# A change to a kernel

A Trainium2 kernel in raw Bass. Each change is traced through the code before it is run; then its result is given, and at the end why.

## The inputs

From the reference program:

~~~python
D_MODEL = 1024
BATCH = 1
SEQ = 256
DEPTH = 1
HEAD_DIM = 64
D_MIX = D_MODEL
MOBA_HEADS = (D_MIX // 2) // HEAD_DIM
NSA_HEADS = (D_MIX // 2) // HEAD_DIM
NSA_KV_GROUPS = 2
MOBA_BLOCK = 256
MOBA_TOPK = 3
MOBA_QCHUNK = 32
NSA_CMP_LEN = 32
NSA_CMP_STRIDE = 16
NSA_CMP_HIDDEN = 256
NSA_SLC_BLOCK = 64
NSA_SLC_TOPN = 16
NSA_WINDOW = 512
NSA_QCHUNK = 64
NSA_N_GATES = 3
REL_BUCKETS = 32
REL_MAX_EXACT = REL_BUCKETS // 2
REL_MAX_DIST = 128
N_BIAS_HEADS = MOBA_HEADS + NSA_HEADS
D_FF = 2816
RMS_EPS = 1e-6
PROJ_SIZES = (MOBA_HEADS * HEAD_DIM,) * 3 + (NSA_HEADS * HEAD_DIM,) + (NSA_KV_GROUPS * HEAD_DIM,) * 6 + (NSA_HEADS * NSA_N_GATES,)
D_IN_PROJ = sum(PROJ_SIZES)
PROJ_SPLITS = tuple(int(s) for s in np.cumsum(PROJ_SIZES)[:-1])
DEPTH_2 = 2
CHUNK = 64
N_MEM = 256
MIX_WIDTH = (D_MODEL * 3) // 4
N_MIX_HEADS = MIX_WIDTH // HEAD_DIM
MEM_WIDTH = D_MODEL - MIX_WIDTH
N_MEM_HEADS = MEM_WIDTH // HEAD_DIM
DECAY_LORA = 64
AAA_LORA = 64
GATE_LORA = 128
def setup_inputs(seed=0):
    out = dict(first_inputs(seed))
    for name, value in second_inputs(seed + 1).items():
        if name != "x":
            out[name + "_2"] = value
    return out
def setup_inputs(seed=0):
    import zlib
    import numpy as np
    out = dict(_drawn_inputs(seed))
    spreads = {}
    factors = {'norm_mix': 2.929,
     'cmp_pos_k': 4.331,
     'norm_ffn2': 2.804,
     'rwkv_w_up_2': 8.0,
     'rwkv_k_k_2': 4.895,
     'rwkv_k_a_2': 2.915,
     'rwkv_lnx_g_2': 8.0,
     'rwkv_lnx_b_2': 8.0}
    for name, (base, spread) in spreads.items():
        noise = np.random.default_rng([zlib.crc32(name.encode()), seed]).standard_normal(out[name].shape)
        drawn = base * np.exp(spread * noise) if base else spread * noise
        out[name] = __import__('jax').numpy.asarray(drawn.astype(out[name].dtype))
    for name, factor in factors.items():
        out[name] = (out[name] * factor).astype(out[name].dtype)
    return out
~~~

## The kernel

This version passes the check below. Parts that the changes do not touch are left out, as marked.

~~~python
import math
from contextlib import ExitStack
import numpy as np
import concourse.bass as bass
from concourse import mybir
F32 = mybir.dt.float32
F32R = mybir.dt.float32r
ALU = mybir.AluOpType
ACT = mybir.ActivationFunctionType
AX = mybir.AxisListType
NT = 256
DM = 1024
# ... lines 13 to 61 left out
    def inc(self, *event, by=1):
        self.n += by
        assert self.count.setdefault(event, self.n) == self.n, event
        return self.sem, by
    def after(self, *event):
        return self, event
# ... lines 68 to 70 left out
    def wait_ge(self, signal, event):
        if not self.real:
            return
        value = signal.count[event]
        if self.passed.get(id(signal), 0) < value:
            self.passed[id(signal)] = value
            self.e.wait_ge(signal.sem, value)
# ... lines 78 to 82 left out
def tiles_and_signals(nc, ctx, k):
# ... lines 84 to 122 left out
    k.s_ea, k.s_ev = sig("ea"), sig("ev")
    k.s_pe, k.s_po = sig("pe"), sig("po")
    k.s_dv, k.s_ac = sig("dv"), sig("ac")
    k.s_as, k.s_am, k.s_ax, k.s_at, k.s_cv, k.s_cc, k.s_ap = (
# ... lines 127 to 143 left out
def hi_to(k, act, last):
    while act.hi <= min(last, NU - 1):
        u = act.hi
        act.hi += 1
        if KINDS[u]:
# ... lines 149 to 152 left out
            act.e.activation(k.whi[n % NHI][:, :], k.raw[raw_slot(u)][:, :], ACT.Copy).then_inc(*k.s_hi.inc(u))
# ... lines 154 to 188 left out
def turn_scalar(k, act, t, used, quarters=QUARTERS, banks=(4, 5, 6, 7)):
    if used is not None:
        act.wait_ge(*k.s_used.after(used))
    for n, (a, g) in enumerate(quarters):
        pv, oh, _ = turned(k, banks[n], a, g)
        act.wait_ge(*k.s_tr.after(t, a, g))
        act.e.activation(oh, pv, ACT.Copy).then_inc(*k.s_xh.inc(t, a, g))
# ... lines 196 to 209 left out
class Rms:
    def __init__(self, k, t, scale, sums, gain, free=None):
        self.k, self.t, self.scale, self.sums, self.gain, self.free = k, t, scale, sums, gain, free
    def add_vector(self, dve, a, h):
# ... lines 214 to 216 left out
        dve.e.scalar_tensor_tensor(out=xs, in0=k.P[2 * a + h][:, :], scalar=self.scale(a), in1=xs, op0=ALU.mult,
# ... lines 218 to 240 left out
class LayerNorm:
    def __init__(self, k, t, scale, sums, gain):
        self.k, self.t, self.scale, self.sums, self.gain = k, t, scale, sums, gain
# ... lines 244 to 250 left out
    def rest_vector(self, dve, a):
# ... lines 252 to 262 left out
        dve.e.tensor_scalar(sm[:, 10 + a:11 + a], sm[:, 4 + a:5 + a], 1.0 / DM, 1e-5 / self.scale ** 2, ALU.mult,
# ... lines 264 to 339 left out
def lead_scalar(k, act, t, u, n, cross, scale=1.0):
    act.wait_ge(*k.s_used.after(u))
    for s in range(2):
        _, low = lead_parts(k, n, s)
        act.e.activation(cross[:, s, :].rearrange("p (a t) -> p a t", a=2), low, ACT.Copy,
                         scale=scale).then_inc(*k.s_tb.inc(t, n, s))
def lead_vector(k, dve, t, n, cross, out, scale=1.0):
    for s in range(2):
        own, _ = lead_parts(k, n, s)
        dve.wait_ge(*k.s_tb.after(t, n, s))
        dve.e.scalar_tensor_tensor(out=out[:, s, :].rearrange("p (a t) -> p a t", a=2), in0=own, scalar=scale,
# ... lines 351 to 364 left out
def scale_pool(k, pool, t, scale, turn, after):
    pool.wait_ge(*after)
    for a in range(2):
        pool.wait_ge(*k.s_tr.after(turn, a, 1))
        pool.e.tensor_scalar(k.x[:, a, :], k.x[:, a, :], ALPHA / scale, None, ALU.mult).then_inc(*k.s_al.inc(t, a))
# ... lines 370 to 419 left out
def wide_scalar(k, act, event, b, cross, scale=1.0):
    act.e.activation(cross.rearrange("p (a t) -> p a t", a=2), wide_parts(k, b)[1], ACT.Copy,
                     scale=scale).then_inc(*k.s_tb.inc(*event))
def wide_vector(k, dve, event, b, cross, out, scale=1.0):
    dve.wait_ge(*k.s_tb.after(*event))
    dve.e.scalar_tensor_tensor(out=out.rearrange("p (a t) -> p a t", a=2), in0=wide_parts(k, b)[0], scalar=scale,
# ... lines 426 to 491 left out
def first_pair_scalar(k, act, t, U):
# ... lines 493 to 498 left out
    for f in range(2):
        act.wait_ge(*k.s_hf.after(t, f))
        hh, _ = hidden(k, f)
        act.e.activation(hh, k.HF[:, f, :].rearrange("p (a t) -> p a t", a=2), ACT.Copy).then_inc(*k.s_hh.inc(t, f))
# ... lines 503 to 515 left out
def ffn_scalar(k, act, t, U, filler=None):
    if t == "f1":
        first_pair_scalar(k, act, t, U)
    for n, (kind, f) in enumerate(ORDER[t]):
# ... lines 520 to 524 left out
        if kind == "g":
# ... lines 526 to 542 left out
            act.e.activation(hh, k.HF[:, f % 2, :].rearrange("p (a t) -> p a t", a=2), ACT.Copy).then_inc(*k.s_hh.inc(t, f))
# ... lines 544 to 624 left out
class Attention:
# ... lines 626 to 632 left out
    def scores_tensor(self, pe, i, need):
        k, h, b = self.k, self.heads[i], self.rs[i % len(self.rs)]
        if i >= len(self.rs):
            pe.wait_ge(*(k.s_am if self.biased else k.s_ax).after(self.name, i - len(self.rs)))
# ... lines 637 to 671 left out
    def vector(self, dve, i):
        k, name, nl = self.k, self.name, len(self.L)
        mx = k.MX
        if i < self.n:
# ... lines 676 to 689 left out
            dve.e.tensor_scalar(mx[:, q + 2:q + 4], mx[:, q:q + 2], -1.0, None, ALU.mult).then_inc(*k.s_am.inc(name, i))
# ... lines 691 to 697 left out
    def scalar(self, act, i):
        k, name, nl = self.k, self.name, len(self.L)
        if i < self.n:
            h, r, q = self.heads[i], i % nl, 4 * (i % 4)
            act.wait_ge(*k.s_am.after(name, i))
            if i >= nl:
                act.wait_ge(*k.s_at.after(name, i - nl))
            for a in range(2):
# ... lines 706 to 708 left out
                last = act.e.activation(self.Pr[r][:, o:o + w], src[:, o:o + w], ACT.Exp, bias=k.MX[:, q + 2 + a:q + 3 + a],
                                        scale=1.0, accum_out=k.DEN[:, d:d + 1])
            last.then_inc(*k.s_ax.inc(name, i))
        if 1 <= i <= self.n and (i - 1) % 3 == 0:
# ... lines 713 to 717 left out
            act.e.activation(self.Pt[r][:, 0:w], k.P[self.rp[j % len(self.rp)]][:, 0:w],
                             ACT.Copy).then_inc(*k.s_cc.inc(name, j))
PAIRS = ((1, 0), (1, 1), (2, 0), (2, 1), (1, 2), (1, 3), (2, 2), (2, 3), (0, 0), (0, 1), (0, 2), (0, 3))
PAIR_COLS = ((0, 128), (128, 256))
def mixer_tiles(k):
# ... lines 723 to 754 left out
    k.MX, k.DEN, k.GT = k.sm[:, 32:48], k.sm[:, 48:112], k.sm[:, 112:160]
# ... lines 756 to 768 left out
def pair_scores_tensor(k, pe, i):
    which, p = PAIRS[i]
    if i:
        pe.wait_ge(*k.s_am.after("mixer", i - 1, 1))
# ... lines 773 to 779 left out
def pair_maxima_vector(k, dve, i):
# ... lines 781 to 784 left out
    for x in range(2):
        q, bias = 8 * (i % 2) + 4 * x, k.BIAS[:, (8 if which else 0) + 2 * p + x, :]
        for a, (o, w) in enumerate(PAIR_COLS):
            dve.e.tensor_tensor_reduce(k.PL[2 * (i % 2) + x][:, o:o + w], k.P[2 + x][:, o:o + w], bias[:, 256 - w:256], 1.0,
                                       -3e38, ALU.add, ALU.max, k.MX[:, q + a:q + a + 1]).then_inc(
                                           *k.s_dv.inc("mixer", "max", i, x, a))
        dve.wait_ge(*k.s_dv.after("mixer", "max", i, x, 1))
        dve.e.tensor_scalar(k.MX[:, q + 2:q + 4], k.MX[:, q:q + 2], -1.0, None, ALU.mult).then_inc(*k.s_am.inc("mixer", i, x))
def pair_exp_scalar(k, act, i):
    for x in range(2):
        t, q, d = k.PL[2 * (i % 2) + x], 8 * (i % 2) + 4 * x, pair_slot(i) + 2 * x
        act.wait_ge(*k.s_am.after("mixer", i, x))
        for a, (o, w) in enumerate(PAIR_COLS):
            last = act.e.activation(t[:, o:o + w], t[:, o:o + w], ACT.Exp, bias=k.MX[:, q + 2 + a:q + 3 + a], scale=1.0,
# ... lines 799 to 829 left out
def pair_copy_scalar(k, act, i):
# ... lines 831 to 833 left out
    act.e.activation(k.PT[0], k.P[4][:, 0:384], ACT.Copy).then_inc(*k.s_c0.inc("mixer", i))
# ... lines 835 to 851 left out
def pairs_high_scalar(k, act, lot):
    b, j = PAIR_LOTS[lot]
    act.e.activation(k.xt[:, j:j + 2, :, 0, :], pairs_to_tiles(k, b), ACT.Copy).then_inc(*k.s_xh.inc("mixer", lot))
# ... lines 855 to 867 left out
def bias_scalar(k, act, j):
    if j == 8:
        act.wait_ge(*k.s_hank.after(1))
        for a in range(2):
            c = 159 - 128 * a
            act.e.activation(k.CB[:, :, a, :], k.HANK[:, :, c:c + 225:16], ACT.Copy).then_inc(*k.s_ea.inc("cb", a))
# ... lines 874 to 917 left out
def cmp_tensor(k, pe, step):
# ... lines 919 to 929 left out
    if step == 1:
        pe.wait_ge(*k.s_ev.after("vc"))
        pe.wait_ge(*k.s_am.after("mixer", 5, 1))
# ... lines 933 to 986 left out
def cmp_scalar(k, act, step):
# ... lines 988 to 990 left out
    if step in CT_STEPS:
        q = CT_STEPS.index(step)
        act.wait_ge(*k.s_pe.after("ct", q))
        act.e.activation(k.CT[0:15, q * 512:(q + 1) * 512], k.P[5][0:15, :], ACT.Copy).then_inc(*k.s_ea.inc("ct", q))
# ... lines 995 to 1004 left out
def mixer_between_tensor(k, pe, i, half):
# ... lines 1006 to 1036 left out
    if i == 12:
        pe.wait_ge(*k.s_am.after("mixer", 11, 1))
# ... lines 1039 to 1094 left out
def mixer_scalar(k, act):
    U, P = U_MIX, k.P
    def head_cols_out(u, b, t, scale, n):
        act.wait_ge(*k.s_used.after(u))
        act.e.activation(t, to_tiles(k, b), ACT.Copy, scale=scale).then_inc(*k.s_ea.inc("qk", n))
# ... lines 1100 to 1107 left out
    for i in range(13):
# ... lines 1109 to 1137 left out
        if i == 8:
            for a in range(2):
                act.wait_ge(*k.s_used.after(U + 15))
                act.e.activation(k.VA[:, a, :], P[a][:, :], ACT.Copy).then_inc(*k.s_ea.inc("va", a))
# ... lines 1142 to 1248 left out
def mem_scalar(k, act, norm):
# ... lines 1250 to 1255 left out
    for a in range(2):
        act.wait_ge(*k.s_used.after(U_MEM))
        act.e.activation(k.MV[:, a, :], k.P[a][:, 0:256], ACT.Copy).then_inc(*k.s_ea.inc("mv", a))
# ... lines 1259 to 1261 left out
    act.e.activation(k.MK, k.P[2][:, :].rearrange("p (j m) -> p j m", j=2), ACT.Copy).then_inc(*k.s_ea.inc("mk"))
# ... lines 1263 to 1302 left out
def rwkv_tiles(k):
# ... lines 1304 to 1316 left out
    k.recall, k.rpr = mem_heads(k, k.MQ), k.raw[U_BORROWED % NRAW][:, 1536:2048]
# ... lines 1318 to 1339 left out
def shifted_scalar(k, act, n):
# ... lines 1341 to 1348 left out
    for s in range(2):
        z = first + s
        act.e.activation(dst[:, z - base, :], projected(k, n, s), ACT.Copy,
                         scale=k.OM[:, z:z + 1]).then_inc(*k.s_ea.inc("z", z))
# ... lines 1353 to 1412 left out
def low_rank_scalar(k, act, n):
# ... lines 1414 to 1423 left out
    for j in (2 * n, 2 * n + 1):
        act.wait_ge(*k.s_ea.after("a", j))
        act.e.activation(k.TP[:, j, :], k.A[:, j, :], ACT.Identity, bias=k.OKA[:, j:j + 1],
                         scale=k.vc[:, V_KA + j:V_KA + j + 1]).then_inc(*k.s_ea.inc("scaled", j))
def decayed_scalar(k, act, j):
    act.wait_ge(*k.s_ev.after("k", j))
    act.e.activation(k.TP[:, j, :], k.Cc[:, j, :], ACT.Exp, scale=DECAY).then_inc(*k.s_ea.inc("tp", j))
    act.wait_ge(*k.s_ea.after("tp", j))
    act.wait_ge(*k.s_po.after("before", j))
    act.e.activation(k.Cc[:, j, :], k.Cc[:, j, :], ACT.Exp, scale=-DECAY).then_inc(*k.s_ea.inc("decay", j))
    act.e.activation(k.LD[:, j, :], k.LD[:, j, :], ACT.Exp, scale=-DECAY).then_inc(*k.s_ea.inc("before", j))
def rwkv_inputs_scalar(k, act):
    U = U_RWKV
    def squares(j):
        act.wait_ge(*k.s_ev.after("z", 6 + j))
        act.e.activation(k.SQ[:, j, :], k.K[:, j, :], ACT.Square,
                         scale=k.vc[:, V_KK + j:V_KK + j + 1]).then_inc(*k.s_ea.inc("sq", j))
# ... lines 1441 to 1461 left out
    act.e.activation(k.DGK, k.LT[:, 1, :], ACT.Copy).then_inc(*k.s_ea.inc("dgk"))
# ... lines 1463 to 1469 left out
    act.e.activation(k.MQ, to_tiles(k, QUERY_BANK), ACT.Copy, scale=0.125).then_inc(*k.s_ea.inc("mq"))
# ... lines 1471 to 1539 left out
        pool.e.tensor_tensor(k.LD[:, j, :], k.Cc[:, j, :], k.LD[:, j, :], ALU.subtract).then_inc(*k.s_po.inc("before", j))
# ... lines 1541 to 1553 left out
def by_tokens_tensor(k, pe, name, src, need, banks, after, through=None):
# ... lines 1555 to 1564 left out
def by_tokens_scalar(k, act, name, dst, banks):
    for n in (0, 2):
        act.wait_ge(*k.s_pe.after("turn", name, n))
        act.e.activation(dst[:, n // 2, 0:512], k.P[banks[n]][:, :], ACT.Copy).then_inc(*k.s_ea.inc("turn", name, n))
# ... lines 1569 to 1604 left out
        src, banks = (k.A, k.K)[m // 3], PRODUCT_BANKS[m % 3]
        if m == 0:
            pe.wait_ge(*k.s_ea.after("mq"))
        if m == 1:
            pe.wait_ge(*k.s_ev.after("bonus", 2))
        if m == 2:
            for n in (0, 2):
                pe.wait_ge(*k.s_ea.after("turn", "v", n))
        if m >= 3:
            pe.wait_ge(*k.s_ev.after("product", m - 3))
        for i in range(4):
            q, j = divmod(4 * (m % 3) + i, 6)
            for hb, p in QUADRANTS:
                c, o = 2 * q + p, 64 * hb
                d = P[banks[hb]][64 * p:64 * p + 64, i * 128:(i + 1) * 128].rearrange("p (s t) -> p s t", s=2)
                last = mm(pe, d, src[o:o + 64, j, c * 64:(c + 1) * 64], k.KR[o:o + 64, j, c, :, :])
        last.then_inc(*k.s_pe.inc("product", m))
        if m == 2:
            pe.wait_ge(*k.s_ev.after("turn", "v", 3))
            gates_tensor(k, pe, 0)
            pe.wait_ge(*k.s_ev.after("turn", "v", 1))
            gates_tensor(k, pe, 1)
        if m == 3:
            pe.wait_ge(*k.s_ea.after("gates", 0))
            gates_tensor(k, pe, 2)
    by_tokens_tensor(k, pe, "k", k.K, [], K_BANKS, [[k.s_ea.after("gates", 2)], [k.s_ea.after("gates", 1)],
                                                    [k.s_ev.after("product", 3)], []])
    by_tokens_tensor(k, pe, "b", k.A, [], B_BANKS, [[k.s_ev.after("product", 4)], [], [k.s_ev.after("product", 5)], []])
def rwkv_products_scalar(k, act):
    by_tokens_scalar(k, act, "v", k.Vt, V_BANKS)
    for n, after in ((0, 1), (2, 2), (1, 2)):
        act.wait_ge(*k.s_pe.after("gates", after))
        act.e.activation(k.GT2[:, 2 * n:2 * n + 2, :], to_tiles(k, GATE_BANKS[n]), ACT.Copy).then_inc(*k.s_ea.inc("gates", n))
    act.wait_ge(*k.s_pe.after("product", 5))
    by_tokens_scalar(k, act, "k", k.Kt, K_BANKS)
    by_tokens_scalar(k, act, "b", k.Bt, B_BANKS)
def rwkv_products_vector(k, dve):
    by_tokens_vector(k, dve, "v", k.Vt, V_BANKS)
    dve.wait_ge(*k.s_ea.after("dgk"))
    for j in range(6):
        dve.wait_ge(*k.s_po.after("wl", j))
    m0 = k.cs[:, C_MLT:C_MLT + 64].unsqueeze(1).to_broadcast([128, 4, 64])
    m1 = k.cs[:, C_MLE:C_MLE + 64].unsqueeze(1).to_broadcast([128, 4, 64])
    for m in range(6):
        d0, d1 = ((k.AT, k.RBT), (k.CTm, k.RKT))[m // 3]
        parts = [(slice(8 * (m % 3) + hb, 8 * (m % 3) + 8, 2),
                  k.P[PRODUCT_BANKS[m % 3][hb]][:, :].rearrange("p (h s t) -> p h s t", h=4, s=2)) for hb in range(2)]
        dve.wait_ge(*k.s_pe.after("product", m))
        for at, pv in parts:
            last = dve.e.tensor_tensor(d0[:, at, :], pv[:, :, 0, :], m0, ALU.mult)
        last.then_inc(*k.s_ev.inc("strict", m))
        for at, pv in parts:
            last = dve.e.tensor_tensor(d1[:, at, :], pv[:, :, 1, :], m1, ALU.mult)
        last.then_inc(*k.s_ev.inc("product", m))
    by_tokens_vector(k, dve, "k", k.Kt, K_BANKS)
    by_tokens_vector(k, dve, "b", k.Bt, B_BANKS)
RECALL_BANKS = 6, 7
def recall_scores_tensor(k, pe, h):
    q, key, P = k.recall[h]["q"], k.recall[h]["k"], k.P[RECALL_BANKS[0]]
    pe.wait_ge(*(k.s_ax.after("recall", h - 1) if h else k.s_ea.after("cv", 2)))
    pe.wait_ge(*k.s_ea.after("mq"))
    for a in range(2):
        last = mm(pe, P[:, a * 256:(a + 1) * 256], q[:, a * 128:(a + 1) * 128], key)
    last.then_inc(*k.s_as.inc("recall", h))
def recall_turn_tensor(k, pe, h):
    if h:
        pe.wait_ge(*k.s_ev.after("memo", h - 1))
    pe.wait_ge(*k.s_ax.after("recall", h))
    for j in range(0, 512, 128):
        last = tr(k, pe, k.P[RECALL_BANKS[1]][:, j:j + 128], k.rpr[:, j:j + 128])
    last.then_inc(*k.s_at.inc("recall", h))
def recall_sums_tensor(k, pe, h):
    pe.wait_ge(*k.s_cc.after("recall", h))
    for a in range(2):
        for s in range(2):
            o = a * 256 + s * 128
            last = mm(pe, k.P[RECALL_BANKS[1]][:, a * 64:(a + 1) * 64], k.rpr[:, o:o + 128], k.recall[h]["v"](s), s == 0, s == 1)
    last.then_inc(*k.s_ap.inc("recall", h))
def recall_maxima_vector(k, dve, h):
    m = k.MX[:, 4 * h:4 * h + 4]
# ... lines 1685 to 1693 stand in the diff
    e = act.e.activation(k.rpr[:, a * 256:(a + 1) * 256], k.P[RECALL_BANKS[0]][:, a * 256:(a + 1) * 256], ACT.Exp,
                         bias=k.MX[:, 4 * h + 2 + a:4 * h + 3 + a], scale=1.0, accum_out=k.DEN[:, 2 * h + a:2 * h + a + 1])
    if a:
        e.then_inc(*k.s_ax.inc("recall", h))
def recall_copy_scalar(k, act, h):
    act.wait_ge(*k.s_at.after("recall", h))
    act.e.activation(k.rpr, k.P[RECALL_BANKS[1]][:, :], ACT.Copy).then_inc(*k.s_cc.inc("recall", h))
def recall_normed_vector(k, dve, h):
    d = k.DEN[:, 2 * h:2 * h + 2]
    dve.wait_ge(*k.s_ax.after("recall", h))
    dve.e.reciprocal(d, d).then_inc(*k.s_dv.inc("rd", "recall", h))
    dve.wait_ge(*k.s_dv.after("rd", "recall", h))
    dve.wait_ge(*k.s_ap.after("recall", h))
    dve.wait_ge(*k.s_as.after("recall", h | 1))
    dve.e.tensor_tensor(k.rmemo[:, h // 2, :, 64 * (h % 2):64 * (h % 2) + 64], k.P[RECALL_BANKS[1]][:, 0:128].rearrange("p (a d) -> p a d", a=2),
                        d.unsqueeze(2).to_broadcast([128, 2, 64]), ALU.mult).then_inc(*k.s_ev.inc("memo", h))
def memo_tensor(k, pe):
    pe.wait_ge(*k.s_ev.after("memo", 3))
    for a in range(2):
        for i in range(2):
            last = tr(k, pe, k.P[MEMO_BANK][:, (2 * a + i) * 128:(2 * a + i) * 128 + 128], k.rmemo[:, i, a, :])
    last.then_inc(*k.s_tr.inc("memo"))
def memo_turned(k):
    return k.P[MEMO_BANK][:, :].rearrange("p (a i t) -> p i a t", a=2, i=2)
def memo_scalar(k, act):
    act.wait_ge(*k.s_tr.after("memo"))
    act.e.activation(k.xt[:, 6:8, :, 0, :], memo_turned(k), ACT.Copy).then_inc(*k.s_xh.inc("memo"))
def memo_vector(k, dve):
    dve.wait_ge(*k.s_xh.after("memo"))
    dve.e.tensor_tensor(k.xt[:, 6:8, :, 1, :], memo_turned(k), k.xt[:, 6:8, :, 0, :].bitcast(F32),
                        ALU.subtract).then_inc(*k.s_xl.inc("memo"))
INV_BANKS = ((0, 1), (2, 3))
TURN_BANKS = 4, 5
VALUE_BANKS, KEY_BANKS = (6, 7, 6), (6, 4, 5)
def part(t, s, e):
    return t[:, 12 * s + 6 * e:12 * s + 6 * e + 6, :]
def crossed(t, s, e, p):
    return t[64 * (p ^ e):64 * (p ^ e) + 64, 12 * s + 6 * e:12 * s + 6 * e + 6, :]
def alternate(t, s, e):
    return t[:, 12 * s + e:12 * s + 12:2, :]
def inverse_x(k, l, s, e):
    return k.s_ev.after("x", l, s, e) if l else k.s_ev.after("x", 0, s)
def cross_products(k, pe, s, l, r, turned_in):
    for j in range(6):
        for p, e in ((0, 0), (1, 0), (0, 1), (1, 1)):
            own, turned_ = 12 * s + 2 * j + e, 12 * s + 6 * e + j
            n, src, dst = (turned_, p ^ e, p) if turned_in else (own, p, p ^ e)
            last = mm(pe, k.P[INV_BANKS[s][e]][64 * dst:64 * dst + 64, j * 64:(j + 1) * 64], l[64 * src:64 * src + 64, n, :],
                      r[64 * src:64 * src + 64, n, :])
    return last
def values_tensor(k, pe, g):
    P = k.P[VALUE_BANKS[g]]
    pe.wait_ge(*(k.s_ea.after("turn", "b", 0), k.s_ev.after("turn", "b", 1), k.s_ea.after("cv", 0))[g])
    for i in range(8):
        q, h = divmod(8 * g + i, 12)
        for o in (0, 64):
            last = mm(pe, P[o:o + 64, i * 64:(i + 1) * 64], k.CTm[o:o + 64, 8 * g + i, :], head_cols(k.Vt[o:o + 64, q, :], h))
    last.then_inc(*k.s_pe.inc("cv", g))
def values_scalar(k, act, g):
    act.wait_ge(*k.s_pe.after("cv", g))
    act.e.activation(k.CV[:, GROUPS[g], :], eight(VALUE_BANKS[g], k), ACT.Copy, scale=-1.0).then_inc(*k.s_ea.inc("cv", g))
def keys_tensor(k, pe, g):
    pe.wait_ge(*(k.s_ax.after("recall", 3), k.s_ea.after("xt", 4, 0), k.s_ea.after("xt", 4, 1))[g])
    for i in range(4):
        a, j = divmod(4 * g + i, 6)
        last = tr(k, pe, k.P[KEY_BANKS[g]][:, i * 128:(i + 1) * 128], k.KR[:, j, 2 * a:2 * a + 2, 0, :].rearrange("p c t -> p (c t)"))
    last.then_inc(*k.s_pe.inc("kk", g))
def reading_keys_scalar(k, act, g):
    act.wait_ge(*k.s_pe.after("kk", g))
    act.e.activation(k.S[5][:, 512 * g:512 * g + 512], k.P[KEY_BANKS[g]][:, :], ACT.Copy).then_inc(*k.s_ea.inc("kk", g))
def rwkv_inverse_tensor(k, pe):
    def level(l, s):
        for e in range(2):
            pe.wait_ge(*inverse_x(k, l - 1, s, e))
        pe.wait_ge(*k.s_po.after("am", l, s))
        cross_products(k, pe, s, k.AM, k.X, False).then_inc(*k.s_pe.inc("t", l, s))
    def update(l, s):
        for e in range(2):
            pe.wait_ge(*(k.s_ea if l < 5 else k.s_ev).after("t", l, s, e))
        pe.wait_ge(*k.s_ev.after("xt", l - 1, s, 0))
        pe.wait_ge(*k.s_ea.after("xt", l - 1, s))
# ... lines 1775 to 1886 left out
def rwkv_inverse_scalar(k, act):
    def first(l, s):
        if l < 5:
            for p in range(2):
                act.wait_ge(*k.s_pe.after("t", l, s))
                act.e.activation(part(k.T1, s, p), six(k, INV_BANKS[s][p]), ACT.Copy).then_inc(*k.s_ea.inc("t", l, s, p))
    def crossing(l, s):
        for p in range(2):
            act.wait_ge(*k.s_ev.after("xt", l, s, 1))
            last = act.e.activation(crossed(k.XT, s, 1, p), six(k, TURN_BANKS[s])[64 * p:64 * p + 64, :, :], ACT.Copy)
# ... lines 1897 to 2018 left out
def rwkv_chunks_scalar(k, act):
    load_root(k, act)
    for g in range(3):
        act.wait_ge(*k.s_pe.after("u0", g))
        act.e.activation(k.U0[:, GROUPS[g], :], eight(U_BANKS[g], k), ACT.Copy).then_inc(*k.s_ea.inc("u0", g))
# ... lines 2024 to 2033 left out
    def high(a):
        for g, (lo, w) in enumerate(TOKEN_PARTS):
            act.wait_ge(*k.s_ev.after("heads", a, g))
            act.e.activation(k.xt[:, lo:lo + w, a, 0, :], k.Y[:, a, lo:lo + w, :], ACT.Copy).then_inc(*k.s_xh.inc("rwo", a, g))
# ... lines 2038 to 2161 left out
def z_scalar(k, act, p):
# ... lines 2163 to 2168 left out
    for h in pair(p):
        act.wait_ge(*k.s_ac.after("abs", h))
        act.e.activation(k.NA[h % 8], k.NA[h % 8], ACT.Exp, scale=-1.0).then_inc(*k.s_na.inc(h))
    for h in pair(p):
        act.wait_ge(*k.s_na.after(h))
        act.e.activation(k.NA[h % 8], k.NA[h % 8], ACT.Ln, bias=1.0, scale=1.0).then_inc(*k.s_ln.inc(h))
# ... lines 2175 to 2234 left out
def stick_high_scalar(k, act, g):
    act.wait_ge(*k.s_used.after(U_SB + 9))
    act.wait_ge(*k.s_zp.after(2 * g + 1))
    act.e.activation(k.xt[:, 2 * g:2 * g + 2, :, 0, :], sums_to_tiles(k, g), ACT.Copy).then_inc(*k.s_xh.inc("sbh", g))
# ... lines 2239 to 2251 left out
def sb_memo_scalar(k, act):
    act.wait_ge(*k.s_used.after(U_SB + 9))
    act.wait_ge(*k.s_tr.after("sbmemo"))
    act.e.activation(k.xt[:, 6:8, :, 0, :], sb_memo_turned(k), ACT.Copy).then_inc(*k.s_xh.inc("sbmemo"))
# ... lines 2256 to 2354 left out
def stick_mixer_scalar(k, act):
    U, P, att = U_SB, k.P, k.recall2
    act.e.preload_act_table_set("natural_log_exp_and_others")
    def head_cols_out(u, b, t, scale, name, n):
        act.wait_ge(*k.s_used.after(u))
        act.e.activation(t[:, 2 * n:2 * n + 2, :], to_tiles(k, b), ACT.Copy, scale=scale).then_inc(*k.s_ea.inc(name, n))
# ... lines 2361 to 2370 left out
    for a in range(2):
        act.wait_ge(*k.s_used.after(U + 4))
        act.e.activation(k.VS[:, a, 0:512], P[a][:, :], ACT.Copy).then_inc(*k.s_ea.inc("vs", 0, a))
# ... lines 2374 to 2390 left out
    act.e.activation(k.VS[:, :, 512:768], to_tiles(k, 0), ACT.Copy).then_inc(*k.s_ea.inc("vs", 1))
# ... lines 2392 to 2503 left out
def pool_program(k, pool):
# ... lines 2505 to 2510 left out
    pool.wait_ge(*k.s_am.after("mixer", 11, 1))
# ... lines 2512 to 2594 left out
def begin_scalar(k, act):
    act.wait_ge(*k.s_dv.after("one"))
    act.e.activation(k.sm[:, 31:32], k.sm[:, 30:31], ACT.Sqrt)
    def high(c):
        act.wait_ge(*k.s_col[c // 2].after())
        act.wait_ge(*k.s_col[0].after())
        act.e.activation(k.xt[:, c, :, 0, :], k.XRAW[:, c, :, :], ACT.Copy,
                         scale=k.GCOL[:, c:c + 1]).then_inc(*k.s_xh.inc("f1", c))
# ... lines 2603 to 2606 left out
    for g in range(4):
# ... lines 2608 to 2611 left out
        act.e.activation(begin_half(k.whi[0])[:, :, w], begin_half(k.raw[0])[:, :, w],
                         ACT.Copy).then_inc(*k.s_hi.inc("part", 0, g))
    for s in range(2):
        w = slice(1024 * s, 1024 * s + 1024)
        act.wait_ge(*k.s_part[1][s].after())
        act.e.activation(k.whi[1][:, w], k.raw[1][:, w], ACT.Copy).then_inc(*k.s_hi.inc("part", 1, s))
# ... lines 2618 to 2626 left out
    act.e.activation(k.RROW, k.P[7][:, 0:256], ACT.Copy).then_inc(*k.s_ea.inc("rrow"))
# ... lines 2628 to 2890 left out
~~~

## The check

Each version is built for the chip and then run in the instruction-level simulator with its race detector on. The run must end, and the outputs must be finite and agree with the reference within bounds. A version can fail by a data race, a semaphore race, a deadlock, NaN or inf, wrong values, a read of memory that it has not written, or a refusal by the build. The simulator fills memory that was never written with NaN and refuses most reads of bytes that still belong to an earlier tile. The race detector takes semaphore waits and drains, with what follows from them, as order. Queue order serves between TensorE's matmuls and transposes, except in the row-tile case below; on another engine it does not order a compute instruction's write after an earlier compute instruction's read, whatever the distance. It also counts as data races, when nothing orders them, two engines on one PSUM bank and 32-partition quadrant, reads included; two matmuls from different row tiles of one tiling mode into one bank and quadrant; and two Pool instructions in which different Q7 cores both read or both write the same 16 partitions, the cores being counted from each operand's start partition. A wait on an engine's compute instruction covers its earlier compute instructions. Most reads of SBUF or PSUM bytes last written under another tensor's name are refused, padding included.

## Change 1, to the kernel above

~~~diff
--- before.py
+++ after.py
@@ -1685,9 +1685,11 @@
     dve.wait_ge(*k.s_as.after("recall", h))
     dve.e.tensor_reduce(m[:, 0:2], k.P[RECALL_BANKS[0]][:, :].rearrange("p (a n) -> p a n", a=2), AX.X,
                         ALU.max).then_inc(*k.s_dv.inc("recall", "max", h))
-    dve.wait_ge(*k.s_dv.after("recall", "max", h))
-    dve.e.tensor_scalar(m[:, 2:4], m[:, 0:2], -1.0, None, ALU.mult).then_inc(*k.s_am.inc("recall", h))
 def recall_exp_scalar(k, act, h, a):
+    if a == 0:
+        m = k.MX[:, 4 * h:4 * h + 4]
+        act.wait_ge(*k.s_dv.after("recall", "max", h))
+        act.e.activation(m[:, 2:4], m[:, 0:2], ACT.Copy, scale=-1.0).then_inc(*k.s_am.inc("recall", h))
     act.wait_ge(*k.s_am.after("recall", h))
     if h:
         act.wait_ge(*k.s_ap.after("recall", h - 1))
~~~

### Trace

1. The diff in order.
   - Hunk part one: `recall_maxima_vector` loses its wait on `s_dv ("recall","max",h)` and the DVE `tensor_scalar` that writes `m[:, 2:4]` and increments `s_am ("recall", h)`.
   - Hunk part two: `recall_exp_scalar`, at `a == 0`, gains `m = k.MX[:, 4*h:4*h+4]`, the same `s_dv` wait on ACT, and an ACT Copy with `scale=-1.0` into `m[:, 2:4]` that increments `s_am ("recall", h)`. SBUF `MX` only; no bank, tile or shape changes.

2. Operand legality. `MX` is `k.sm[:, 32:48]`, 16 columns. For h=0 the copy reads MX 0:2 and writes 2:4; for h=1, 4:6 into 6:8; for h=3, 12:14 into 14:16. Input and output are disjoint and in bounds. ACTIVATE computes `func(scale*in+bias)`, so Copy with -1.0 gives the negated maximum. Legal, and the value is right.

3. Is the ACT read ordered after the maxima? The `tensor_reduce` increments `s_dv ("recall","max",h)`, and ACT waits for exactly that event. Closed by `act.wait_ge(*k.s_dv.after("recall", "max", h))`.

4. Is the exp ordered after the copy on the same engine? Bias `MX[:, 4*h+2+a]` is a pointer operand just written by ACT. Queue order would not be enough, but `act.wait_ge(*k.s_am.after("recall", h))` remains behind the increment. At a=1 no copy is issued and the earlier wait still covers it. The data order is right if that count is right.

5. PSUM bank 6. PE writes scores for h=1 after `s_ax ("recall",0)`. That exp follows the `s_am` wait, the copy and the maximum, so the DVE read of bank 6 precedes PE's rewrite. The DVE's lost self-wait leaves no reader there: `recall_normed_vector` waits on `s_ax` itself.

6. What value does `("recall", h)` have on `s_am`? The lines are `self.n += by` and `assert self.count.setdefault(event, self.n) == self.n`, and `wait_ge` uses `signal.count[event]`. There is one `n` per signal, advanced in the order in which the Python code emits increments, whatever engine executes them. Before the change every printed `s_am.inc` was on DVE: `Attention.vector`, `pair_maxima_vector` and `recall_maxima_vector`. Count order was then DVE's own execution order. Now four increments are emitted from scalar code.

7. Emission order. The code is separated by engine: `mixer_scalar`, `rwkv_products_vector`, and one `pool_program` that spans phases (it waits on `("mixer", 11, 1)`). The `self.real` test in `wait_ge` shows a pass that only collects counts, which lets an engine wait on events emitted later. This fits whole engine programs emitted one after another. The driver lines are left out, so both engine orders need a trial.

8. Scalar program emitted before vector. Recall 0..3 receive counts 1..4. The DVE events follow: taking the mixer alone, `("mixer",0,0)` becomes 5, `("mixer",0,1)` 6, and `("mixer",11,1)` 28. At run time the mixer runs first. DVE makes its first two increments, so the semaphore is 2. ACT in `pair_exp_scalar` needs 5 for x=0, and PE at i=1 needs 6. The missing four increments sit in ACT's queue behind that very wait. This is a standstill; other earlier DVE users only add the same amount to both sides.

9. Vector program emitted before scalar. The mixer's counts stay 1..24. Recall 0..3 come after all DVE increments, including any emitted for a later phase. `stick_mixer_scalar` takes `att = k.recall2`, and `Attention.vector` increments `s_am` for each head. With four such heads after the mixer, they become 25..28 and recall 0 becomes 29. At run time ACT increments to 25 and then waits for 29. The DVE increments of the later layer need the RWKV layer's result, which needs recall. Standstill again. Whether `recall2` is an `Attention` object is on a line left out; without later DVE increments this order would work.

10. Could emission instead go phase by phase over all engines? Then counts would be mixer 24, recall 25..28, and the later ones after, matching run time; DVE's later increments would follow ACT's through `s_ax ("recall",h)`. The cross-phase `pool_program` speaks against that, though the driver is not printed.

11. Weighing. Data order, bytes and operands close at steps 2 to 5. The fault is the move of the increments on a shared counter to another engine: event counts follow emission and no longer the execution sequence. In scalar-first emission the stop comes at the first mixer wait, in vector-first emission at recall 0, given later `Attention` use. Both are waits for a count that only instructions behind them can supply, on every schedule. A semaphore race is second, since two engines now increment `s_am`. The forecast is a deadlock.

Verdict before the run: it deadlocks (chance of passing: 14 in 100).

### Result

The version deadlocked.

~~~text
DeadlockException: Deadlock detected!
simulate(): machine quiescent with 53 timeline(s) still parked — deadlock:
  core 0 I-14400: parked on SemWait { wait: SyncWait { sync_type: semaphore, id: 169, ant_name: Some("s_ax"), wait_mode: sem_ge_imm, wait_value: Some(2), wait_reg: None }, receive_overhead_ns: 7 }
  core 0 I-2574: parked on SemWait { wait: SyncWait { sync_type: semaphore, id: 144, ant_name: Some("s_used"), wait_mode: sem_ge_imm, wait_value: Some(41), wait_reg: None }, receive_overhead_ns: 0 }
  core 0 I-3096: parked on SemWait { wait: SyncWait { sync_type: semaphore, id: 168, ant_name: Some("s_am"), wait_mode: sem_ge_imm, wait_value: Some(28), wait_reg: None }, receive_overhead_ns: 8 }
  core 0 I-391: parked on SemWait { wait: SyncWait { sync_type: semaphore, id: 168, ant_name: Some("s_am"), wait_mode: sem_ge_imm, wait_value: Some(5), wait_reg: None }, receive_overhead_ns: 8 }
[cut]
~~~

## Trying a fix

Step 8 found it. `wait_value` 5 on `s_am` is ("mixer", 0, 0) after four recall counts; 28 is ("mixer", 11, 1), likely Pool's wait. The `s_ax` and `s_used` lines are likely downstream; the message is cut. The ACT copy needs an ACT-incremented signal: `s_ea`.

~~~diff
--- before.py
+++ after.py
@@ -1690,6 +1690,6 @@
         m = k.MX[:, 4 * h:4 * h + 4]
         act.wait_ge(*k.s_dv.after("recall", "max", h))
-        act.e.activation(m[:, 2:4], m[:, 0:2], ACT.Copy, scale=-1.0).then_inc(*k.s_am.inc("recall", h))
-    act.wait_ge(*k.s_am.after("recall", h))
+        act.e.activation(m[:, 2:4], m[:, 0:2], ACT.Copy, scale=-1.0).then_inc(*k.s_ea.inc("recall", "negmax", h))
+    act.wait_ge(*k.s_ea.after("recall", "negmax", h))
     if h:
         act.wait_ge(*k.s_ap.after("recall", h - 1))
~~~

Every printed `s_am` increment is on DVE again, and every printed `s_ea` increment is on ACT, so both counts follow execution. Mixer counts return to 1 to 24. The copy's wait on `s_dv` orders it behind earlier users of `MX`. The remaining risks are a left-out wait on the old event, and a later DVE write that relied on the removed self-wait. Both look small. Chance of passing: 87 in 100.

The patched version passed the check.

The pass confirms that raising the copy's event on `s_ea` ends the standstill and that no left-out line needed the old event; no chip ran it. It is a cure: the counts return to execution order, with no wait added beyond the one renamed. The negation stays on ACT, and only the signal of its event differs from change 1. That the `s_dv` wait covers earlier users of `MX` rests partly on left-out lines.

## Why change 1 failed

`inc` does `self.n += by` and stores the total per event, so a wait value follows emission order over all engines. Before the change every printed `s_am` increment was on DVE, so one program fixed both the counts and the execution order. A chip would be harmed too, since the waits built into the program cannot be met.

The trace in hindsight. The forecast was right, by the real cause. Steps 6 and 8 decided it, and the message settles in effect the driver order that step 7 left open: recall's increments were counted before the mixer's. Step 9 rested on a supposed `recall2` use and four supposed heads, and step 10 on an unseen driver; neither order was run. Step 11's "on every schedule" holds for the emission order that the message shows. The semaphore race that it put second was not reported, and in the patched version the printed `s_am` increments are on DVE alone.

To carry over. When an instruction moves to another engine together with its increment on a signal that numbers events by emission, recount the events of that signal in emission order and compare with run-time order. Where the two differ, give the moved increment a signal whose counts follow run-time order, such as one that its new engine alone raises.
